# A change to a kernel

A Trainium2 kernel in raw Bass. Each change is traced through the code before it is run; then its result is given, and at the end why.

## The inputs

From the reference program:

~~~python
D_MODEL = 1024
BATCH = 1
SEQ = 512
DEPTH = 1
DEC_BATCH = 1
DEC_SEQ = 32
PAST_LEN = 256
CHUNK = 64
REC_BLOCK = CHUNK // 4
HG_HEADS = 4
HG_DK = 128
HG_DV = 128
GDN_HEADS = 4
GDN_DK = 128
GDN_DV = 128
CONV_W = 4
D_FF = -(-(8 * D_MODEL) // (3 * 256)) * 256
N_MOD = 6
EPS = 1e-6
HG_QK = HG_HEADS * HG_DK
HG_V = HG_HEADS * HG_DV
GDN_QK = GDN_HEADS * GDN_DK
GDN_V = GDN_HEADS * GDN_DV
CONV_CH = 2 * GDN_QK + GDN_V
IN_SIZES = (HG_QK, HG_QK, HG_V, HG_V, GDN_QK, GDN_QK, GDN_V, GDN_HEADS, GDN_HEADS, GDN_V, D_MODEL, D_MODEL)
D_IN = 2 * HG_QK + 2 * HG_V + 2 * GDN_QK + 2 * GDN_V + 2 * GDN_HEADS + 2 * D_MODEL
kernel_name = "hybrid_hgrn2_gdn_streaming_step"
_drawn_inputs = setup_inputs
def setup_inputs(seed: int = 0) -> dict:
    key = jax.random.key(seed)
    ks = jax.random.split(key, 24)
    nrm = lambda k, shape, scale: jax.random.normal(k, shape, jnp.float32) * scale
    dt = jnp.exp(jax.random.uniform(ks[15], (DEPTH, GDN_HEADS), jnp.float32, math.log(1e-3), math.log(1e-1)))
    return {
        "x_prompt": nrm(ks[0], (BATCH, SEQ, D_MODEL), 1.0),
        "x_sample": nrm(ks[1], (DEC_BATCH, DEC_SEQ, D_MODEL), 1.0),
        "state_hgrn": nrm(ks[2], (DEPTH, DEC_BATCH, HG_HEADS, HG_DK, HG_DV), 0.5),
        "state_gdn": nrm(ks[3], (DEPTH, DEC_BATCH, GDN_HEADS, GDN_DK, GDN_DV), 0.1),
        "state_conv": nrm(ks[4], (DEPTH, DEC_BATCH, CONV_W - 1, CONV_CH), 1.0),
        "c_prompt": nrm(ks[5], (BATCH, D_MODEL), 1.0),
        "c_sample": nrm(ks[6], (DEC_BATCH, D_MODEL), 1.0),
        "w_ada": nrm(ks[7], (DEPTH, D_MODEL, N_MOD * D_MODEL), 0.5 * D_MODEL ** -0.5),
        "b_ada": nrm(ks[8], (DEPTH, N_MOD * D_MODEL), 0.02),
        "norm_mix": 1.0 + nrm(ks[9], (DEPTH, D_MODEL), 0.02),
        "w_in": nrm(ks[10], (DEPTH, D_MODEL, D_IN), D_MODEL ** -0.5),
        "hg_lb": nrm(ks[11], (DEPTH, HG_QK), 1.0),
        "hg_norm": 1.0 + nrm(ks[12], (DEPTH, HG_DV), 0.02),
        "conv_w": nrm(ks[13], (DEPTH, CONV_W, CONV_CH), CONV_W ** -0.5),
        "gdn_a_log": jnp.log(jax.random.uniform(ks[14], (DEPTH, GDN_HEADS), jnp.float32, 1.0, 16.0)),
        "gdn_dt_bias": dt + jnp.log(-jnp.expm1(-dt)),
        "gdn_norm": 1.0 + nrm(ks[16], (DEPTH, GDN_DV), 0.02),
        "w_proj_a": nrm(ks[17], (DEPTH, HG_V, D_MODEL), HG_V ** -0.5),
        "w_proj_b": nrm(ks[18], (DEPTH, GDN_V, D_MODEL), GDN_V ** -0.5),
        "w_out": nrm(ks[19], (DEPTH, D_MODEL, D_MODEL), D_MODEL ** -0.5),
        "norm_ffn": 1.0 + nrm(ks[20], (DEPTH, D_MODEL), 0.02),
        "w_up": nrm(ks[21], (DEPTH, D_MODEL, 2 * D_FF), D_MODEL ** -0.5),
        "w_down": nrm(ks[22], (DEPTH, D_FF, D_MODEL), D_FF ** -0.5),
        "final_norm": 1.0 + nrm(ks[23], (D_MODEL,), 0.02),
    }
def setup_inputs(seed=0):
    import zlib
    import numpy as np
    out = dict(_drawn_inputs(seed))
    spreads = {}
    factors = {'state_hgrn': 4.965, 'hg_norm': 8.0, 'gdn_norm': 8.0, 'norm_ffn': 8.0, 'final_norm': 2.903}
    for name, (base, spread) in spreads.items():
        noise = np.random.default_rng([zlib.crc32(name.encode()), seed]).standard_normal(out[name].shape)
        drawn = base * np.exp(spread * noise) if base else spread * noise
        out[name] = jnp.asarray(drawn.astype(out[name].dtype))
    for name, factor in factors.items():
        out[name] = (out[name] * factor).astype(out[name].dtype)
    return out
~~~

## The kernel

This version passes the check below. Parts that the changes do not touch are left out, as marked.

~~~python
from contextlib import ExitStack
import numpy as np
import concourse.bass as bass
from concourse import mybir
F32 = mybir.dt.float32
F32R = mybir.dt.float32r
U32 = mybir.dt.uint32
ALU = mybir.AluOpType
ACT = mybir.ActivationFunctionType
P = 128
D = 1024
KD = D // P
SEQ, DEC = 512, 32
TOK = SEQ + DEC
HALF = TOK // 2
NH = 4
CONV_W = 4
D_FF = 2816
KF = D_FF // P
QUAD = 32
# ... lines 21 to 23 left out
N_CHUNK = SEQ // P
CHUNKS = N_CHUNK + 1
FILLS = [(0, 1), (2, 3), (4,)]
QSCALE = float(P) ** -0.5
EARLY = 4
THIRDS = [range(0, 3), range(3, 6), range(6, KD)]
# ... lines 30 to 45 stand in the diff
BETWEEN = [
    (('g_x', 0, 0), 1), (('g_y', 0, 2), 1), (('g_y', 0, 4), 4), (('g_y', 0, 6), 2), (('g_u', 0, 0), 3),
# ... lines 48 to 67 left out
ROW = TOK + 8
# ... lines 69 to 76 left out
    def __init__(self, w, nk, src, k0, group, first, last, m=P, cols=None):
        self.w, self.nk, self.src, self.k0, self.group = w, nk, src, k0, group
        self.first, self.last, self.m, self.cols = first, last, m, cols or m
def make_plan(t):
    jobs, groups, plan, quicks = [], [], [], []
    def tile(w, c0, m=P):
        return w[:, c0:c0 + m].rearrange("(k p) m -> p k m", p=P)
    def add(kind, arg, parts):
        g = len(groups)
        for n, part in enumerate(parts):
# ... lines 87 to 92 left out
        add(kind, arg, [dict(w=tile(t["w_in"], c0), nk=KD, src="h", k0=0)])
    def do(name, *arg):
        plan.append((name, *arg))
# ... lines 96 to 142 left out
        left = list(parts)
# ... lines 144 to 159 left out
        plan.extend(s for s in steps if s[0] not in ("job", "half"))
# ... lines 161 to 188 left out
    gagb = lambda: add("gagb", 0, [dict(w=t["w_in"][:, 3584:3584 + 2 * NH].rearrange("(k p) m -> p k m", p=P),
                                         nk=KD, src="h", k0=0, m=QUAD + NH, cols=2 * NH)])
# ... lines 191 to 250 left out
    for k, m, inside, after in (("b", EARLY - 1, O_ORDER[0:1], O_ORDER[1:3]), ("a", EARLY, O_ORDER[3:4], O_ORDER[4:6]),
                                ("b", EARLY, O_ORDER[6:7], O_ORDER[7:8])):
# ... lines 253 to 266 left out
    for m in range(KD):
        add("out", m, [dict(w=tile(t["w_out"], m * P), nk=KD, src="y", k0=0)])
    plan.insert(len(plan) - 1, ("split", len(jobs) + 1))
# ... lines 270 to 275 stand in the diff
        for c0 in (0, D_FF):
# ... lines 277 to 285 stand in the diff
            nxt = u + 1 if u < us[-1] else None
            for p in range(len(PRODUCTS)):
# ... lines 288 to 322 left out
            if nxt is not None:
                do("q_hi", nxt, 3)
                do("q_lo", nxt, 3)
# ... lines 326 to 328 left out
        do("q_alo", us[-1])
# ... lines 330 to 352 stand in the diff
        add("down", m, [dict(w=t["w_down"][k0 * P:(k0 + nk) * P, m * P:(m + 1) * P].rearrange("(k p) m -> p k m", p=P),
                             nk=nk, src="a", k0=k0) for k0, nk in ((PART, KD), (PART + KD, KF - PART - KD))])
# ... lines 355 to 360 left out
        plan.extend(s for s in steps if s[0] == "job")
# ... lines 362 to 371 left out
        while plan[at][0] not in stops:
# ... lines 373 to 393 left out
        if plan[n][0] in ("g_norm", "onorm"):
# ... lines 395 to 406 left out
    for before, count in BETWEEN:
        at = next(i for i, x in enumerate(plan) if key(x) == before)
# ... lines 409 to 430 left out
def build(nc, t, outs):
    jobs, groups, plan, quicks = make_plan(t)
# ... lines 433 to 441 left out
    for kind, _, _ in groups:
# ... lines 443 to 445 left out
    split = [i for i in range(len(jobs)) if i not in quick_at]
# ... lines 447 to 451 left out
    ending = len(groups) - 1
# ... lines 453 to 460 left out
    order = [nth(n) for n in range(len(plan))]
# ... lines 462 to 466 left out
    with ctx:
        def sb(name, shape, dt=F32):
            return ctx.enter_context(nc.sbuf_tensor(name, shape, dt))
        def sem(name):
            return ctx.enter_context(nc.semaphore(name))
# ... lines 472 to 479 left out
        mod = sb("mod", [P, 6 * KD, 2])
        gain = sb("gain", [P, 2, KD])
# ... lines 482 to 485 left out
        w_hi = sb("w_hi", [P, 2, KD, P], F32R)
        w_lo = sb("w_lo", [P, 2, KD, P], F32R)
        h_at = (nc.sbuf_base + 31) // 32 * 32
        h_hi = sb("h_hi", [P, KD, ROW], F32R)
        h_lo = sb("h_lo", [P, KD, ROW], F32R)
# ... lines 491 to 495 left out
        val = sb("val", [P, 2, TOK])
        base = (nc.sbuf_base + 31) // 32 * 32
        room = 229344 - base
        where = dict(rec=base, mix=base, ffn=base)
        def at(phase, name, shape, dt=F32, off=None):
            if off is None:
                off = where[phase]
                where[phase] = off + (int(np.prod(shape[1:])) * 4 + 31) // 32 * 32
                assert where[phase] <= base + room, (phase, name, where[phase] - base, room)
            return nc.alloc_sbuf_tensor_at(name, shape, dt, offset=off)
        row, tile = TOK * 4, CHUNKS * 2 * P * 4
        xT = at("rec", "xT", [P, KD, TOK])
# ... lines 508 to 522 left out
        S = at("rec", "S", [P, 3, 2, P])
# ... lines 524 to 580 left out
        where["mix"] += 2 * KD * row
        o_hi = at("mix", "o_hi", [P, 2 * NH, TOK], F32R)
        o_lo = at("mix", "o_lo", [P, 2 * NH, TOK], F32R)
        gate = at("mix", "gate", [P, 2, TOK])
        ya = at("mix", "ya", [P, 2, TOK])
# ... lines 586 to 591 stand in the diff
        x7_lo = at("ffn", "x7_lo", [P, 7, KP, HALF], F32R)
        x7 = at("ffn", "x7", [P, 7, KP, HALF], off=x7_at + 7 * KP * HALF * 4)
        ytok = at("ffn", "ytok", [P, CHUNKS, D], off=x7_at)
        sum_hi = at("ffn", "sum_hi", [P, 4, KP, P], F32R)
        sum_lo = at("ffn", "sum_lo", [P, 4, KP, P], F32R)
# ... lines 597 to 603 left out
        b12 = at("ffn", "b12", [P, KP, HALF], off=near + 2 * 2 * row)
        w_aside["ffn"] = (at("ffn", "up0_hi", [P, KD, P], F32R, off=near + 3 * 2 * row),
                          at("ffn", "up0_lo", [P, KD, P], F32R, off=near + 3 * 2 * row + KD * P * 4))
        ff_shift = at("ffn", "ff_shift", [P, 2, 2, 2])
        g_act = sq
        partial = nc.alloc_sbuf_tensor_at("partial", [P, 4, HALF], F32, offset=rn_at)
        def a_tile(m):
            j = m if m < PART else m - PART
            return a_near[:, j, :, :] if j < 5 else a_far[:, j - 5, :, :]
# ... lines 613 to 616 left out
        src = dict(h=(h_hi, h_lo), o=(o_hi, o_lo), y=(y_hi, y_lo), h2=(h_hi, h_lo))
# ... lines 618 to 628 left out
        G = ctx.enter_context(nc.psum_tensor("G", [P, 2, 2, 512], F32))
# ... lines 630 to 644 left out
        job_done = sem("job_done")
# ... lines 646 to 658 left out
        silu_done = sem("silu_done")
        rn_ready = sem("rn_ready")
        rn_used = sem("rn_used")
        val_ready = sem("val_ready")
        hi_ready = sem("hi_ready")
        lo_ready = sem("lo_ready")
# ... lines 665 to 693 left out
        x_scaled = sem("x_scaled")
        x_shifted = sem("x_shifted")
        x_summed = sem("x_summed")
        x7_hi_done = sem("x7_hi_done")
        x7_lo_done = sem("x7_lo_done")
        sum_ready = dict(pool=sem("sum_ready_pool"), dve=sem("sum_ready_dve"))
        q_hi_done = sem("q_hi_done")
        q_lo_done = sem("q_lo_done")
        q_done = sem("q_done")
        q_kept = sem("q_kept")
        q_out = sem("q_out")
# ... lines 705 to 718 left out
        def bc(ap, n):
            return ap.unsqueeze(len(ap.shape)).broadcast_to([*ap.shape, n])
        def mid(ap, n):
            return ap.unsqueeze(1).broadcast_to([ap.shape[0], n, ap.shape[1]])
        def slot_view(g):
            return G[:, g % 2, :, 0:HALF]
        def halves(ap):
            return ap.rearrange("p (n t) -> p n t", n=2)
        def wait_bank(eng, n):
            who, k = freed[n]
            eng.wait_ge(bank_user[who], k)
        def wait_slot(eng, g):
            who, k = slot_freed[g]
            eng.wait_ge(slot_user[who], k)
# ... lines 733 to 738 left out
        GROUPS = [slice(0, SEQ), slice(SEQ, TOK)]
# ... lines 740 to 748 left out
        def spot(*step):
            return plan.index(step)
# ... lines 751 to 767 left out
        groups_at = {(kind, arg): g for g, (kind, arg, _) in enumerate(groups)}
# ... lines 769 to 776 left out
            return pair if name[0] == "g" else 2 + pair
        run_first = {}
        for u, (i, m) in enumerate(quicks):
            run_first[u] = u if not u or quicks[u - 1][0] + 2 != i else run_first[u - 1]
        groups_before = {u: sum(x[0] == "evac" for x in plan[:plan.index(("q_mul", u, 0))]) for u in run_first.values()}
        run_ends = {groups_before[f]: max(u for u in run_first if run_first[u] == f) for f in groups_before}
        def q_bank(u, which):
            first = run_first[u]
            s = groups_before[first] % 2
            if which == "x":
                return G[:, (s + u - first) % 2, 0, 0:HALF]
            return G[:, s if which == "y" else 1 - s, 1, 0:HALF]
# ... lines 789 to 798 stand in the diff
            eng.wait_ge(sum_ready[who], len(own) * u + own.index(what) + 1)
        def sum_of(u, what):
# ... lines 801 to 803 left out
        def a_no(u):
            return 4 * KD + quicks[u][1]
# ... lines 806 to 849 left out
        for i, job in enumerate(jobs):
# ... lines 851 to 935 left out
        def _(act):
            steps = [0]
            pend = []
            seen = dict(conv=0, og=0, val=0)
# ... lines 940 to 948 left out
            def split_weights(i):
# ... lines 950 to 960 left out
                elif nth_ring[i] >= 2:
# ... lines 962 to 972 stand in the diff
                dst = pend.pop()
                act.wait_ge(cy_ready, seen["conv"])
                loaded[0] = "silu"
                act.activation(dst[:, 0:SEQ], cy[:, 0:SEQ], ACT.Silu)
                act.activation(dst[:, SEQ:TOK], cy[:, SMP:SMP + DEC], ACT.Silu).then_inc(conv_ready, 1)
            def rnorm(n, count):
                q, bank = norms[n], first_fill[n]
                dst = rn[:, q % 2, :]
                ln_exp_tables()
                if q >= 2:
                    act.wait_ge(rn_used, q - 1)
                for k, cols_ in enumerate(GROUPS):
                    act.wait_ge(fill_done, bank + k + 1)
                    act.activation(dst[:, cols_], R[:, (bank + k) % 4, 0:cols_.stop - cols_.start], ACT.Ln,
                                   bias=eps[:, 0:1], scale=1.0 / count).then_inc(bank_user["act"], 1)
                wait_bank(act, bank + 1)
                act.activation(dst, dst, ACT.Exp, scale=-0.5).then_inc(rn_ready, 1)
            def read_banks(n, k0, pieces, func=ACT.Copy, scale=1.0):
                for k, (dst, view) in enumerate(pieces):
                    act.wait_ge(fill_done, first_fill[n] + k0 + k + 1)
# ... lines 993 to 1006 left out
            for n, step in enumerate(plan):
                name, a = step[0], step[1:]
# ... lines 1009 to 1028 stand in the diff
                    hi = quick_weights(u, what)[0]
                    if what == "g":
                        wait_weights(act, i)
                        act.wait_ge(job_done, ring[nth_ring[i] - 2] + 1)
                        act.activation(hi, raw[:, i % RAW, :, :], ACT.Copy).then_inc(q_hi_done, 1)
                    elif what == "d":
# ... lines 1035 to 1037 left out
                        act.activation(hi, raw_block(u, 2, 2), ACT.Copy).then_inc(q_hi_done, 1)
                    else:
                        wait_sum(act, u, what)
                        act.activation(hi, w_sum[:, what - 1, :, :], ACT.Copy).then_inc(q_hi_done, 1)
                elif name == "q_read":
                    u, r = a
                    act.wait_ge(q_done, 7 * u + READS[r] + 1)
# ... lines 1045 to 1051 stand in the diff
                    act.wait_ge(q_out, 3 * u + (3, 1)[h])
                    loaded[0] = "silu"
                    x = q_halves(g_act[:, u % 2, :])[h]
                    act.activation(x, x, ACT.Silu).then_inc(q_silu_done, 1)
                elif name == "q_ahi":
                    v = a_no(a[0])
                    act.wait_ge(val_ready, v + 1)
                    act.activation(a_tile(quicks[a[0]][1])[:, 0, :], val[:, v % 2, :], ACT.Copy).then_inc(hi_ready, 1)
# ... lines 1060 to 1104 left out
                elif name == "h1":
                    act.wait_ge(gain_ready, a[0] + 1)
                    for k in (2 * a[0], 2 * a[0] + 1):
                        seen["val"] += 1
                        for g, cols_ in enumerate(GROUPS):
                            ins = act.activation(h_hi[:, k, cols_], xT[:, k, cols_], ACT.Identity,
                                                 bias=mod[:, k, g:g + 1], scale=gain[:, g, k:k + 1])
# ... lines 1112 to 1210 left out
                elif name == "evac":
                    g = a[0]
                    kind, arg, _ = groups[g]
# ... lines 1214 to 1240 left out
                    elif kind in ("hi", "hq"):
                        pair, h = arg
                        wait_group(act, g)
                        dst = inp[:, pair, h, :]
# ... lines 1245 to 1262 left out
                    elif kind == "gate":
                        k, m = (0, 1)[arg[0] == "b"], arg[1]
                        if m == 0:
                            wait_bank(act, last_bank[spot("g_o", 1, 3)])
# ... lines 1267 to 1269 left out
                        elif m > EARLY:
                            wait_slot(act, groups_at[("pa", "pb")[k], m - 1])
                        wait_group(act, g)
                        loaded[0] = "sigmoid"
                        act.activation(halves(gate_row(k, m)), slot_view(g), ACT.Sigmoid)\
                            .then_inc(slot_user["act"], 1)
                    elif kind == "pa":
                        if arg == 0:
# ... lines 1278 to 1284 stand in the diff
                        for grp, cols_ in enumerate(GROUPS):
# ... lines 1286 to 1296 stand in the diff
            later = []
            seen = dict(val=0, conv=0, u=0, s=0)
# ... lines 1299 to 1304 left out
            def split_weights(i):
                job = jobs[i]
                dve.wait_ge(w_hi_done, nth_split[i] + 1)
                if i == gab:
                    hi, lo = weights(i)
                    for q in range(2):
                        at_ = slice(q * QUAD, q * QUAD + NH)
                        ins = dve.tensor_tensor(lo[:, :, at_], raw[:, i % RAW, :, q * NH:(q + 1) * NH],
                                                hi[:, :, at_].bitcast(F32), ALU.subtract)
                    ins.then_inc(w_lo_done, 1)
                    return
                hi, lo = (w[:, 0:job.nk, 0:job.m] for w in weights(i))
                dve.tensor_tensor(lo, raw[:, i % RAW, 0:job.nk, 0:job.m], hi.bitcast(F32),
# ... lines 1318 to 1340 stand in the diff
            def bank(n, k):
                dve.wait_ge(fill_done, first_fill[n] + k + 1)
                return (first_fill[n] + k) % 4
            def copy_packed(n, dst, mask, lv):
# ... lines 1345 to 1366 left out
            for n, step in enumerate(plan):
                name, a = step[0], step[1:]
                if name in ("job", "duo", "split_next"):
                    if a[-1] == out0:
                        low_parts()
                    if follows.get(a[-1]) not in (None, *early) and (name == "split_next" or a[-1] not in woven):
# ... lines 1373 to 1401 stand in the diff
                    u, what = a
                    i = quicks[u][0]
# ... lines 1404 to 1409 left out
                    dve.tensor_tensor(w_sum[:, what - 1, :, :], *sum_of(u, what), ALU.add).then_inc(sum_ready["dve"], 1)
                elif name == "q_lo":
                    u, what = a
                    i = quicks[u][0]
                    hi, lo = quick_weights(u, what)
                    dve.wait_ge(q_hi_done, 6 * u + PREPARED.index(what) + 1)
                    if what in (1, 2):
                        wait_sum(dve, u, 2 * what)
                    x = raw[:, i % RAW, :, :] if what == "g" else raw_block(u, 2, 2) if what == "d" else w_sum[:, what - 1, :, :]
                    dve.tensor_tensor(lo, x, hi.bitcast(F32), ALU.subtract).then_inc(q_lo_done, 1)
                elif name == "q_c12":
                    u = a[0]
                    low_parts()
                    dve.wait_ge(q_done, 7 * u + 4)
                    dve.wait_ge(q_kept, 4 * u + 3)
                    dve.tensor_tensor(q_halves(g_act[:, u % 2, :])[1], q_bank(u, "y"), partial[:, 2, :], ALU.add)\
                        .then_inc(q_out, 1)
                elif name == "q_c22":
                    u = a[0]
                    dve.wait_ge(q_kept, 4 * u + 4)
                    dve.tensor_tensor(q_halves(val[:, a_no(u) % 2, :])[1], partial[:, 3, :], partial[:, 1, :], ALU.add)\
                        .then_inc(q_out, 1)
# ... lines 1432 to 1446 left out
                elif name == "q_alo":
                    v = a_no(a[0])
                    hi, lo = (a_tile(quicks[a[0]][1])[:, part, :] for part in range(2))
# ... lines 1450 to 1662 left out
                elif name in ("g_o", "h_o"):
# ... lines 1664 to 1674 left out
                    for h in range(2):
# ... lines 1676 to 1678 left out
                        else:
                            last = (c + 1) * P - 1 if c < N_CHUNK else TOK - 1
# ... lines 1681 to 1724 left out
                elif name == "ogate":
# ... lines 1726 to 1730 left out
                    wait_slot(dve, groups_at["og", hd])
                    dve.tensor_tensor(x, o[:, hd, :], og_row(hd), ALU.mult).then_inc(val_ready, 1)
                    low_parts(1)
                elif name == "last":
                    if a[0] == 0:
                        dve.wait_ge(half_done, 1)
                    else:
                        wait_group(dve, ending)
                    whole, spans = LAST[a[0]]
                    m = KD - 1
                    for grp, span in enumerate(spans):
                        start = span.start - whole.start
                        ins = dve.scalar_tensor_tensor(xT[:, m, span], G[:, ending % 2, a[0], start:start + span.stop - span.start],
                                                       mod[:, 5 * KD + m, grp:grp + 1], xT[:, m, span], ALU.mult, ALU.add)
                    link(ins)
                    span = whole
                    dve.tensor_tensor(sq[:, 0, span], xT[:, m, span], xT[:, m, span], ALU.mult).then_inc(acc_ready, 1)
                    if a[0] == 0:
                        dve.wait_ge(fill_done, last_bank[spot("y_t", m - 2)] + 1)
                    dve.tensor_scalar(val[:, m % 2, span], xT[:, m, span],
                                      vT[:, NA + VB["final"] + m:NA + VB["final"] + m + 1], None,
                                      ALU.mult).then_inc(yT_ready, 1)
                elif name == "tail":
                    dve.wait_ge(tok_rn, a[0] + 1)
                    wait_bank(dve, last_bank[spot("y_t", KD - 2)])
                    for c in TAIL[a[0]][::2]:
                        L = length(c)
                        dve.tensor_scalar(ytok[0:L, c, 0:D - P], ytok[0:L, c, 0:D - P], rn_tok[0:L, 2 * c:2 * c + 1], None,
                                          ALU.mult).then_inc(y_scaled["dve"], 1)
                elif name == "evac":
                    g = a[0]
                    kind, arg, _ = groups[g]
                    s = g % 2
                    done = slot_user["dve"]
                    if kind == "gagb":
                        wait_slot(dve, g)
                        dve.wait_ge(sp_log, 1)
                        dve.tensor_scalar(vec4[:, 3:4], vec4[:, 2:3], -1.0, None, ALU.mult)
                        ga = acc[0:NH, :]
                        dve.tensor_scalar(rows[:, 0, :], ga, vec4[:, 0:1], 0.0, ALU.add, ALU.max)
                        link(dve.tensor_scalar(rows[:, 1, :], ga, vec4[:, 0:1], None, ALU.add))
                        dve.scalar_tensor_tensor(rows[:, 1, :], rows[:, 0, :], -2.0, rows[:, 1, :], ALU.mult,
                                                 ALU.add).then_inc(x_rows, 1)
                    elif kind in ("pa", "pb"):
                        wait_group(dve, g)
                        k = 0 if kind == "pa" else 1
                        wait_slot(dve, groups_at["gate", ("ab"[k], arg)])
# ... lines 1778 to 1782 left out
                        if kind == "pa":
                            x = new_val(y_hi[:, arg, :], y_lo[:, arg, :])
                            dve.tensor_tensor(x, ya[:, 0, :], ya[:, 1, :], ALU.add).then_inc(val_ready, 1)
                    elif g != ending and kind in ("out", "down", "down_a"):
# ... lines 1787 to 1790 left out
                        for grp, half, inside, cols_ in PIECES:
                            ins = dve.scalar_tensor_tensor(xT[:, arg, cols_], G[:, s, half, inside],
                                                           mod[:, v * KD + arg, grp:grp + 1], xT[:, arg, cols_],
                                                           ALU.mult, ALU.add)
# ... lines 1795 to 1801 stand in the diff
                            ins.then_inc(val_ready, 1)
                        if kind != "down_a":
                            add_square(arg, 1 if kind == "out" else 2)
                        if kind == "out" and arg == KD - 1:
                            low_parts()
                        if kind == "down":
                            if arg >= 2:
                                dve.wait_ge(fill_done, last_bank[spot("y_t", arg - 2)] + 1)
# ... lines 1810 to 1812 left out
                    elif kind == "ffg":
                        if arg == 0:
                            mean_rn = rnorm(spot("sums"))
                        wait_group(dve, g)
                        dve.tensor_tensor(halves(g_act[:, arg % 2, :]), slot_view(g), halves(mean_rn), ALU.mult)
# ... lines 1818 to 1832 stand in the diff
            def fill(n, k, products):
# ... lines 1834 to 1839 left out
            def products(*parts, ks=None):
                for k in range(jobs[parts[0][0]].nk) if ks is None else ks:
                    for i, half in parts:
                        job = jobs[i]
                        cols_ = slice(HALF, TOK + 2 if job.src == "h2" else TOK) if half else slice(0, HALF)
                        if job.group == ending:
                            cols_ = LAST[half][0]
                        out = G[0:job.m, job.group % 2, half, 0:cols_.stop - cols_.start]
                        at = job.k0 + k
                        need = vals_before[job.src] + (O_ORDER.index(at) if job.src == "o" else at) + 1
                        if need > seen["lo"]:
                            pe.wait_ge(lo_ready, need)
                            seen["lo"] = need
                        wh, wl = (w[:, k, 0:job.m] for w in weights(i))
                        xh, xl = moving(job, k, cols_)
# ... lines 1855 to 1875 left out
            def wait_lv(pair, lv):
                wait_bank(pe, last_bank[spot("g_y", pair, lv)])
            pe.wait_ge(ident_in, 16)
            for n, step in enumerate(plan):
                name, a = step[0], step[1:]
                if name == "job":
                    i = a[0]
                    job = jobs[i]
                    g = job.group
                    if job.first and g >= 2:
                        wait_slot(pe, g - 2)
                        if g in run_ends:
                            pe.wait_ge(q_out, 3 * run_ends[g] + 1)
                        elif g - 1 in run_ends:
                            pe.wait_ge(val_ready, a_no(run_ends[g - 1]) + 1)
                    pe.wait_ge(w_lo_done, nth_split[i] + 1)
                    products((i, 0), ks=range(KD - 1) if i == out0 else THIRDS[0] if i in woven else None)
                elif name == "half":
                    if a[0] == out0:
                        products((a[0], 1), ks=range(KD - 1))
                        products((a[0], 0), (a[0], 1), ks=(KD - 1,))
                    else:
                        products((a[0], 1), ks=THIRDS[0] if a[0] in woven else None)
                elif name == "more":
                    products((a[0], a[1]), ks=THIRDS[a[2]])
                elif name == "q_mul":
                    u, p = a
                    first = run_first[u]
                    what, b = PRODUCTS[p]
                    bank = "xyxyxzx"[p]
                    if p == 0:
                        if u < first + 2:
                            wait_slot(pe, groups_before[first] - 2 + u - first)
                        else:
                            pe.wait_ge(val_ready, a_no(u - 2) + 1)
                    elif p == 1 and u > first:
                        pe.wait_ge(q_out, 3 * (u - 1) + 1)
                    elif p == 5:
                        if u == first:
                            wait_slot(pe, groups_before[first] - 1)
                        else:
                            pe.wait_ge(q_out, 3 * u)
                    if p in (2, 3, 4, 6):
# ... lines 1919 to 1925 stand in the diff
                    out = q_bank(u, bank)
                    for k in range(KP):
                        wh, wl = hi[:, k, :], lo[:, k, :]
# ... lines 1929 to 1940 left out
                elif name == "first_chunks":
                    wait_slot(pe, jobs[a[0]].group - 2)
# ... lines 1943 to 2169 left out
    low = np.stack([m[0:QUAD, 0:QUAD].T for m in levels[:LAST_SMALL + 1]], 1)
    low = np.tile(low, (P // QUAD, 1, 1)).astype(np.float32)
# ... lines 2172 to 2177 left out
    row = lambda *names: np.concatenate([x[n].reshape(-1, P) for n in names])
# ... lines 2179 to 2208 left out
~~~

## The check

Each version is built for the chip and then run in the instruction-level simulator with its race detector on. The run must end, and the outputs must be finite and agree with the reference within bounds. A version can fail by a data race, a semaphore race, a deadlock, NaN or inf, wrong values, a read of memory that it has not written, or a refusal by the build. The simulator fills memory that was never written with NaN and refuses most reads of bytes that still belong to an earlier tile.

## Change 1, to the kernel above

~~~diff
--- before.py
+++ after.py
@@ -30,16 +30,20 @@
 PACK = 2 * N_CHUNK
 LAST_SMALL = 4
 STAGES = 4
-PLAIN = 4
+PLAIN = 5
 PART = 10
 KP = KD // 2
 SUM_BY = {1: "pool", 2: "dve", 4: "dve", 3: "pool"}
 SUM_ORDER = (1, 2, 4, 3)
-PRODUCTS = (("g", 0), (1, 1), (2, 2), (4, 3), (3, 4), ("g", 5), ("d", 6))
 SUM_USED = {1: 2, 2: 3, 4: 4, 3: 5}
 READS = (0, 1, 2, 4)
 PREPARED = ("g", 1, 2, 4, 3, "d")
-B11, NT1, NT2, B22, T3, B21, T4 = range(7)
+T4, B11, NT1, NT2, B22, T3, B21 = range(7)
+B12 = 7
+NORMED = (B11, B12, B22, B21)
+SUMMED = (NT1, NT2, T3, T4)
+ROUNDED = (B11, NT1, B22, NT2, T3, B21, T4)
+PRODUCTS = (("g", B11), (1, NT1), (2, NT2), (4, B22), (3, T3), ("g", B21), ("d", T4))
 SUMS_AT = 4
 ADA_TILES = 4 * KD
 HK = D // 2
@@ -270,6 +274,7 @@
     def up(m):
         add("ffg", m, [dict(w=tile(t["w_up"], m * P), nk=KD, src="h2", k0=0)])
         add("ffu", m, [dict(w=tile(t["w_up"], D_FF + m * P), nk=KD, src="h2", k0=0)])
+        do("up_mul", m)
     def quick(m):
         u = len(quicks)
         quicks.append((len(jobs), m))
@@ -277,9 +282,9 @@
             jobs.append(Job(tile(t["w_up"], c0 + m * P), KD, "x7", 0, None, True, True))
         return u
     def prepare(u):
-        return [("q_add", u, 1), ("q_add", u, 2), ("q_hi", u, "g"), ("q_hi", u, 1), ("q_lo", u, "g"), ("q_hi", u, 2),
-                ("q_lo", u, 1), ("q_add", u, 4), ("q_hi", u, 4), ("q_lo", u, 2), ("q_add", u, 3), ("q_lo", u, 4),
-                ("q_hi", u, 3), ("q_lo", u, 3), ("q_hi", u, "d"), ("q_lo", u, "d")]
+        return [("q_add", u, 1), ("q_add", u, 2), ("q_hi", u, 1), ("q_lo", u, 1), ("q_hi", u, 2), ("q_add", u, 4)], \
+               [("q_hi", u, "g"), ("q_lo", u, "g"), ("q_lo", u, 2), ("q_hi", u, 4), ("q_add", u, 3)], \
+               [("q_lo", u, 4), ("q_hi", u, 3), ("q_lo", u, 3), ("q_hi", u, "d"), ("q_lo", u, "d")]
     def quick_run(ms):
         us = [quick(m) for m in ms]
         for u in us:
@@ -330,23 +335,39 @@
     def behind_step(step, *steps):
         at = plan.index(step) + 1
         plan[at:at] = steps
+    u0 = len(jobs)
     for n in range(2):
-        do("first_chunks", len(jobs) + n)
+        do("first_chunks", u0 + n)
+    do("split", u0 + 2)
     do("sums")
-    u0 = len(jobs)
+    for b in NORMED[:3]:
+        do("x_norm", b)
+    do("x_shift", B11)
     duo(lambda: up(0))
     for m in range(1, PLAIN):
         up(m)
-    behind_step(("duo", u0, u0 + 1), *[("x_norm", k) for k in (0, 2, 4, 6, 1, 3, 5, 7)])
-    behind_step(("half", u0 + 2), *[("x_sum", j) for j in (NT1, NT2, T3, T4)])
-    for i, blocks in ((3, (B11, NT1)), (4, (NT2,)), (5, (B22, T3)), (6, (B21, T4))):
-        behind_step(("half", u0 + i), *[(x, b) for b in blocks for x in ("x_hi", "x_lo")])
-    behind_step(("half", u0 + 7), *prepare(0))
+    first, last = u0 + 2, u0 + 2 * PLAIN - 1
+    later_mul = ("up_mul", 0)
+    plan.remove(later_mul)
+    behind_step(("duo", u0, u0 + 1), ("split_hi", first + 1))
+    behind_step(("half", first), ("split_lo", first + 1), ("x_norm", B21), ("x_shift", B12), later_mul)
+    behind_step(("half", first + 1), ("x_sum", NT1), ("x_hi", B11), ("x_shift", B22), ("x_lo", B11))
+    behind_step(("half", first + 2), ("x_sum", NT2), ("x_shift", B21), ("x_hi", NT1))
+    behind_step(("half", first + 3), ("x_sum", T3), ("x_lo", NT1), ("x_hi", B22), ("x_sum", T4), ("x_hi", NT2))
+    behind_step(("half", first + 4), ("x_lo", B22), ("x_hi", T3))
+    behind_step(("half", first + 5), ("x_lo", NT2), ("x_hi", B21), ("x_lo", T3))
+    behind_step(("half", first + 6), ("x_hi", T4), ("x_lo", B21))
+    sums, high, low = prepare(0)
+    behind_step(("half", last), ("x_lo", T4), *sums, *high)
+    plan.extend(low)
     quick_run(range(PLAIN, PART))
     for m in range(KD):
         add("down_a", m, [dict(w=t["w_down"][k0 * P:(k0 + nk) * P, m * P:(m + 1) * P].rearrange("(k p) m -> p k m", p=P),
-                               nk=nk, src="a", k0=k0) for k0, nk in ((0, PART - KD), (PART - KD, KD))])
-    behind_step(("half", len(jobs) - 2), *prepare(len(quicks)))
+                               nk=nk, src="a", k0=k0) for k0, nk in ((0, PART // 2), (PART // 2, PART // 2))])
+    sums, high, low = prepare(len(quicks))
+    behind_step(("half", len(jobs) - 2), *sums)
+    behind_step(("half", len(jobs) - 1), *high)
+    plan.extend(low)
     quick_run(range(PART, KF))
     for m in range(KD):
         mark = len(plan)
@@ -586,6 +607,7 @@
         assert where["mix"] == base + 36 * row
         y_hi = at("mix", "y_hi", [P, KD, TOK], F32R)
         y_lo = at("mix", "y_lo", [P, KD, TOK], F32R, off=base + KD * row)
+        xg = at("ffn", "xg", [P, KD, TOK], off=base + 2 * KD * row)
         where["ffn"] += KD * row
         x7_at = where["ffn"]
         x7_hi = at("ffn", "x7_hi", [P, 7, KP, HALF], F32R)
@@ -789,10 +811,8 @@
         def raw_block(u, i, j):
             at_ = (quicks[u][0] + i - 1) % RAW
             return raw[:, at_, j - 1:KD:2, :]
-        def x_places(k):
-            if k % 2:
-                return x7[:, B21, k // 2, :], x7[:, B22, k // 2, :]
-            return x7[:, B11, k // 2, :], b12[:, k // 2, :]
+        def x_block(b):
+            return b12[:, :, :] if b == B12 else x7[:, b, :, :]
         def wait_sum(eng, u, what):
             who = SUM_BY[what]
             own = [s for s in SUM_ORDER if SUM_BY[s] == who]
@@ -962,11 +982,11 @@
                     act.wait_ge(job_done, ring[nth_ring[i] - 2] + 1)
                 act.activation(weights(i)[0][:, 0:job.nk, 0:job.m], raw[:, i % RAW, 0:job.nk, 0:job.m],
                                ACT.Copy).then_inc(w_hi_done, 1)
-            def split_val(dst):
+            def split_val(dst, src=None):
                 v = seen["val"]
                 seen["val"] += 1
                 act.wait_ge(val_ready, v + 1)
-                act.activation(dst, val[:, v % 2, :], ACT.Copy).then_inc(hi_ready, 1)
+                act.activation(dst, val[:, v % 2, :] if src is None else src, ACT.Copy).then_inc(hi_ready, 1)
             def conv_silu():
                 if not pend:
                     return
@@ -1009,20 +1029,27 @@
                 if name in ("job", "duo", "split_next"):
                     if follows.get(a[-1]) not in (None, *early) and (name == "split_next" or a[-1] not in woven):
                         split_weights(follows[a[-1]])
-                elif name == "x_norm":
-                    k = a[0]
-                    act.wait_ge(x_scaled, order[n] + 1)
-                    left, right = x_places(k)
-                    for dst, g in ((left, 0), (right[:, 0:SEQ - HALF], 0), (right[:, SEQ - HALF:HALF], 1)):
-                        ins = act.activation(dst, dst, ACT.Identity, bias=mod[:, 3 * KD + k, g:g + 1])
+                elif name == "x_shift":
+                    b = a[0]
+                    act.wait_ge(x_scaled, NORMED.index(b) + 1)
+                    x = x_block(b)
+                    for j in range(KP):
+                        k = 2 * j + (b in (B21, B22))
+                        for g, cols_ in ((0, slice(0, SEQ - HALF)), (1, slice(SEQ - HALF, HALF))) \
+                                if b in (B12, B22) else ((0, slice(0, HALF)),):
+                            ins = act.activation(x[:, j, cols_], x[:, j, cols_], ACT.Identity, bias=mod[:, 3 * KD + k, g:g + 1])
                     ins.then_inc(x_shifted, 1)
                 elif name == "x_hi":
                     b = a[0]
-                    if b in (NT1, NT2, T3, T4):
-                        act.wait_ge(x_summed, (NT1, NT2, T3, T4).index(b) + 1)
+                    if b in SUMMED:
+                        act.wait_ge(x_summed, SUMMED.index(b) + 1)
                     else:
-                        act.wait_ge(x_shifted, KD)
+                        act.wait_ge(x_shifted, NORMED.index(b) + 1)
+                    if b not in (T4, B11, NT1, NT2):
+                        act.wait_ge(x_scaled, len(NORMED))
                     act.activation(x7_hi[:, b, :, :], x7[:, b, :, :], ACT.Copy).then_inc(x7_hi_done, 1)
+                elif name == "up_mul":
+                    split_val(a_tile(a[0])[:, 0, :])
                 elif name == "q_hi":
                     u, what = a
                     i = quicks[u][0]
@@ -1045,7 +1072,7 @@
                     if u:
                         act.wait_ge(q_out, 3 * (u - 1) + (3, 2, 1, 2)[r])
                     else:
-                        act.wait_ge(val_ready, a_no(0))
+                        wait_slot(act, groups_before[0] - 1)
                     act.activation(partial[:, r, :], q_bank(u, "y" if r == 1 else "x"), ACT.Copy).then_inc(q_kept, 1)
                 elif name == "q_silu":
                     u, h = a
@@ -1278,7 +1305,7 @@
                             act.wait_ge(state_out, 32 * len(units))
                         split_val(y_hi[:, arg, :])
                     elif kind == "out":
-                        split_val(h_hi[:, arg, 0:TOK])
+                        split_val(h_hi[:, arg, 0:TOK], xg[:, arg, :])
                     elif kind == "ffg":
                         wait_slot(act, g)
                         loaded[0] = "silu"
@@ -1286,11 +1313,6 @@
                             x = g_act[:, arg % 2, cols_]
                             ins = act.activation(x, x, ACT.Silu, bias=ff_shift[:, 0, arg % 2, grp:grp + 1])
                         ins.then_inc(silu_done, 1)
-                    elif kind == "ffu":
-                        v = seen["val"]
-                        seen["val"] += 1
-                        act.wait_ge(val_ready, v + 1)
-                        act.activation(a_tile(arg)[:, 0, :], val[:, v % 2, :], ACT.Copy).then_inc(hi_ready, 1)
         @block.vector
         def _(dve):
             steps = [0]
@@ -1318,23 +1340,23 @@
                                   ALU.subtract).then_inc(w_lo_done, 1)
             def low_parts(keep=0):
                 while len(later) > keep:
-                    v, hi, lo, shift = later.pop(0)
+                    v, hi, lo, shift, x = later.pop(0)
                     dve.wait_ge(hi_ready, v + 1)
                     if shift is None:
-                        ins = dve.tensor_tensor(lo, val[:, v % 2, :], hi.bitcast(F32), ALU.subtract)
+                        ins = dve.tensor_tensor(lo, x, hi.bitcast(F32), ALU.subtract)
                     else:
                         for g, cols_ in enumerate(GROUPS):
                             ins = dve.scalar_tensor_tensor(lo[:, cols_], val[:, v % 2, cols_], shift[:, g:g + 1],
                                                            hi[:, cols_].bitcast(F32), ALU.add, ALU.subtract)
                     ins.then_inc(lo_ready, 1)
-            def new_val(hi, lo, shift=None):
+            def new_val(hi, lo, shift=None, x=None):
                 v = seen["val"]
                 seen["val"] += 1
                 low_parts(1)
                 if v >= 2:
                     dve.wait_ge(lo_ready, v - 1)
-                later.append((v, hi, lo, shift))
-                return val[:, v % 2, :]
+                later.append((v, hi, lo, shift, val[:, v % 2, :] if x is None else x))
+                return later[-1][-1]
             def rnorm(n):
                 dve.wait_ge(rn_ready, norms[n] + 1)
                 return rn[:, norms[n] % 2, :]
@@ -1373,29 +1395,23 @@
                         split_weights(follows[a[-1]])
                     low_parts()
                 elif name == "x_norm":
-                    k = a[0]
-                    mean_rn = rnorm(spot("sums"))
-                    left, right = x_places(k)
-                    for dst, g, cols_ in ((left, 0, slice(0, HALF)), (right[:, 0:SEQ - HALF], 0, slice(HALF, SEQ)),
-                                          (right[:, SEQ - HALF:HALF], 1, slice(SEQ, TOK))):
-                        ins = dve.scalar_tensor_tensor(dst, xT[:, k, cols_], gain[:, g, k:k + 1], mean_rn[:, cols_],
-                                                       ALU.mult, ALU.mult)
-                    ins.then_inc(x_scaled, 1)
+                    b = a[0]
+                    cols_ = slice(HALF, TOK) if b in (B12, B22) else slice(0, HALF)
+                    dve.tensor_tensor(x_block(b), xg[:, int(b in (B21, B22)):KD:2, cols_],
+                                      mid(rnorm(spot("sums"))[:, cols_], KP), ALU.mult).then_inc(x_scaled, 1)
                 elif name == "x_sum":
                     j = a[0]
-                    dve.wait_ge(x_shifted, KP if j == NT1 else KD)
-                    if j == NT1:
-                        ins = dve.tensor_tensor(x7[:, j, :, :], x7[:, B11, :, :], b12[:, :, :], ALU.subtract)
-                    elif j == T3:
-                        ins = dve.tensor_tensor(x7[:, j, :, :], x7[:, B22, :, :], b12[:, :, :], ALU.subtract)
+                    dve.wait_ge(x_shifted, (2, 3, 3, 4)[SUMMED.index(j)])
+                    if j in (NT1, T3):
+                        ins = dve.tensor_tensor(x_block(j), x_block(B11 if j == NT1 else B22), x_block(B12), ALU.subtract)
                     else:
                         dve.wait_ge(x_summed, 1 if j == NT2 else 2)
-                        ins = dve.scalar_tensor_tensor(x7[:, j, :, :], x7[:, NT1 if j == NT2 else NT2, :, :], -1.0,
-                                                       x7[:, B22 if j == NT2 else B21, :, :], ALU.mult, ALU.subtract)
+                        ins = dve.scalar_tensor_tensor(x_block(j), x_block(NT1 if j == NT2 else NT2), -1.0,
+                                                       x_block(B22 if j == NT2 else B21), ALU.mult, ALU.subtract)
                     ins.then_inc(x_summed, 1)
                 elif name == "x_lo":
                     b = a[0]
-                    dve.wait_ge(x7_hi_done, b + 1)
+                    dve.wait_ge(x7_hi_done, ROUNDED.index(b) + 1)
                     dve.tensor_tensor(x7_lo[:, b, :, :], x7[:, b, :, :], x7_hi[:, b, :, :].bitcast(F32), ALU.subtract)\
                         .then_inc(x7_lo_done, 1)
                 elif name == "q_add" and SUM_BY[a[1]] == "dve":
@@ -1795,7 +1811,7 @@
                         ins.then_inc(done, 1)
                         wait_slot(dve, g)
                         if kind == "out":
-                            x = new_val(h_hi[:, arg, 0:TOK], h_lo[:, arg, 0:TOK])
+                            x = new_val(h_hi[:, arg, 0:TOK], h_lo[:, arg, 0:TOK], x=xg[:, arg, :])
                             for grp, cols_ in enumerate(GROUPS):
                                 ins = dve.tensor_scalar(x[:, cols_], xT[:, arg, cols_], gain[:, grp, arg:arg + 1], None,
                                                         ALU.mult)
@@ -1818,15 +1834,23 @@
                         dve.tensor_copy(ff_shift[:, 0, arg % 2, :], G[:, s, 1, HALF:HALF + 2]).then_inc(done, 1)
                     elif kind == "ffu":
                         wait_group(dve, g)
-                        x = new_val(*(a_tile(arg)[:, part, :] for part in range(2)))
-                        dve.tensor_tensor(halves(x), slot_view(g), halves(mean_rn), ALU.mult)
+                        v = seen["val"]
+                        seen["val"] += 1
+                        low_parts()
+                        dve.wait_ge(lo_ready, v - 1)
+                        dve.tensor_tensor(halves(val[:, v % 2, :]), slot_view(g), halves(mean_rn), ALU.mult)
                         dve.tensor_copy(ff_shift[:, 1, arg % 2, :], G[:, s, 1, HALF:HALF + 2]).then_inc(done, 1)
-                        wait_slot(dve, g)
-                        dve.wait_ge(silu_done, arg + 1)
-                        for grp, cols_ in enumerate(GROUPS):
-                            ins = dve.scalar_tensor_tensor(x[:, cols_], x[:, cols_], ff_shift[:, 1, arg % 2, grp:grp + 1],
-                                                           g_act[:, arg % 2, cols_], ALU.add, ALU.mult)
-                        ins.then_inc(val_ready, 1)
+                elif name == "up_mul":
+                    m = a[0]
+                    v = seen["val"] - 1
+                    x = val[:, v % 2, :]
+                    wait_slot(dve, groups_at["ffu", m])
+                    dve.wait_ge(silu_done, m + 1)
+                    for grp, cols_ in enumerate(GROUPS):
+                        ins = dve.scalar_tensor_tensor(x[:, cols_], x[:, cols_], ff_shift[:, 1, m % 2, grp:grp + 1],
+                                                       g_act[:, m % 2, cols_], ALU.add, ALU.mult)
+                    ins.then_inc(val_ready, 1)
+                    later.append((v, *(a_tile(m)[:, part, :] for part in range(2)), None, x))
         @block.tensor
         def _(pe):
             seen = dict(s=0, lo=0)
@@ -1919,7 +1943,7 @@
                         pe.wait_ge(q_kept, 4 * u + {2: 1, 3: 2, 4: 3, 6: 4}[p])
                     pe.wait_ge(q_lo_done, 6 * u + PREPARED.index(what) + 1)
                     if u == 0:
-                        pe.wait_ge(x7_lo_done, b + 1)
+                        pe.wait_ge(x7_lo_done, ROUNDED.index(b) + 1)
                     hi, lo = quick_weights(u, what)
                     if what == "g":
                         hi, lo = (w[:, p // 5:KD:2, :] for w in (hi, lo))
~~~

### Trace

1. The diff in order.
 - Constants: `PLAIN` goes 4→5; product numbers, `NORMED`, `SUMMED`, `ROUNDED` and `PRODUCTS` are redefined. `PREPARED` stays as context.
 - Plan: `up_mul` is split off `ffu`; `prepare` returns three lists in a new order; the x steps are rescheduled; `down_a` parts become 5+5.
 - Memory: `xg` is added, [P, 8, 544] at `base + 16*row`.
 - ACT: `split_val` gains a source; `x_shift` and the `x_hi` waits change; the first `q_read` waits on a slot; the `ffu` branch goes.
 - DVE: `low_parts` and `new_val` carry x; `x_norm`, `x_sum`, `x_lo`, `out`, `ffu` and `up_mul` change.
 - PE: `x7_lo_done` is counted through `ROUNDED`.

2. Does `xg` land on live bytes? With row = 2176, `xg` covers rows 16..24 from `base`. `o_hi` starts after `where["mix"] += 2 * KD * row`, so it has rows 16..24 as well; the assert at 36 rows agrees (16+8+8+2+2). The first write of `xg` is in the evac of `out` 0, after `wait_group`. TensorE finishes matmuls in program order (the Trainium skill, TensorE page), and the `out` matmuls need y from `pa` and `pb`, so the reads of `o_hi` are over. This one closes.

3. Does `xg` meet the x7 buffers? One block is 4*272*4 = 4352 bytes, two rows. `x7_hi` begins at row 8: T4 8..10, B11 10..12, NT1 12..14, NT2 14..16, B22 16..18, T3 18..20, B21 20..22. The last three lie on `xg`, and `if b not in (T4, B11, NT1, NT2): act.wait_ge(x_scaled, len(NORMED))` holds exactly those until all four `x_norm` are done. `x7` and `x7_lo` share rows 22..36; only T4 (22..24) meets `xg`, and its writer, `x_sum` T4, waits for `x_shifted` 4, which follows the fourth `x_norm`. Closed by those two waits.

4. Are the x counters in step with the plan? `x_norm` goes B11, B12, B22, then B21 behind half `first`. `x_shift` goes B11, B12, B22, B21, the order of `NORMED`. `x_sum` goes NT1, NT2, T3, T4, with needs 2, 3, 3, 4. `x_hi` goes B11, NT1, B22+NT2, T3, B21, T4; `x_lo` goes B11, NT1, B22, NT2+T3, B21, T4. Both equal `ROUNDED`. In-place `x_lo` follows every `x_sum` reading its block: NT1 is read at `first+2` and overwritten at `first+3`; NT2 is read at `first+3` and overwritten at `first+5`. No gap here.

5. Shapes in `x_norm`: `xg[:, 0 or 1:8:2, cols_]` is [P, 4, 272], `mid(..., KP)` is [P, 4, 272], and the block is [P, 4, 272], all in SBUF. Odd k go to B21 and B22 as before; the group split at 240 is kept in `x_shift`. Legal and consistent.

6. Does `up_mul` keep the val numbering? `ffu` takes v, and `up_mul` uses `seen["val"] - 1`. The moved `("up_mul", 0)` sits behind half `first`, before `ffu` 1 takes the next v. ACT's `split_val` waits for `val_ready` v+1; `later` then gets the low part. For m=4, v=36; `q_c12` calls `low_parts()` before quick values pass. `g_act` slot 0 is read by `up_mul` 4 and reused by quick 0, whose first printed writer `q_c12` is a later DVE step. Some writers are left out and decide nothing here.

7. The first `q_read` writes `partial`, placed at `rn_at`. Its wait becomes `wait_slot(act, groups_before[0] - 1)`, the slot of `ffu` 4, raised by the `tensor_copy` after the last read of `mean_rn`. That closes the overlap. `split_hi` and `split_lo` handlers are not printed; nothing is concluded from them.

8. Does the new `prepare` order agree with `PREPARED = ("g", 1, 2, 4, 3, "d")`? Its users: `dve.wait_ge(q_hi_done, 6 * u + PREPARED.index(what) + 1)` and `pe.wait_ge(q_lo_done, 6 * u + PREPARED.index(what) + 1)`. The old list issued `q_hi` as g, 1, 2, 4, 3, d and `q_lo` likewise. The new lists concatenated, `*sums, *high`, then `low`, give `q_hi` as 1, 2, g, 4, 3, d and `q_lo` as 1, g, 2, 4, 3, d.

9. Values for u=0. ACT raises `q_hi_done` to 1 for product 1, 2 for 2, and 3 for "g". DVE:
 - `q_lo` 1 waits for 2: met after `q_hi` 2, more than needed.
 - `q_add` 4 follows, with no wait on `q_hi_done`.
 - `q_lo` "g" waits for 0+0+1 = 1: already met, while `q_hi` "g" raises the count to 3.
 - `q_lo` 2 waits for 3, enough.
 So `dve.tensor_tensor(lo, x, hi.bitcast(F32), ALU.subtract)` for "g" reads `hi` of "g" with no wait on the ACT copy `act.activation(hi, raw[:, i % RAW, :, :], ACT.Copy)` that writes it.

10. Could another wait cover it? Between `q_lo` 1 and `q_lo` "g" the DVE has only `q_add` 4. The `wait_sum` inside `q_lo` is for what in (1, 2) only and concerns sums. The ACT stream goes straight from `q_hi` 2 to `q_hi` "g", so the two run side by side. Engines are ordered only by semaphores (the Trainium skill, architecture page). Nothing printed orders them.

11. The PE side. `PRODUCTS[0]` is ("g", B11), with wait `q_lo_done` ≥ 1. The first increment now comes from `q_lo` 1, so the PE can start on lo of "g" before `q_lo` "g" has written it; `x7_lo_done` 1 was met long before. Product 1 waits for 2, which covers both. The same holds for the first quick of the second run, where `prepare(len(quicks))` is used; its first count is 6u+1. For quicks in mid-run the order sits in partly left-out lines.

12. Deadlock? `q_lo` 1 needs `q_hi` 2, which needs DVE's earlier `q_add` 2; it is issued before. `q_add` keeps 1, 2, 4, 3 as in `SUM_ORDER`. All printed waits look backward in the plan. `down_a` at 5+5 keeps nk ≤ 8.

13. Weighing: the address reuse and x counters hold; the counter table for quick weights no longer matches the order of issue. An ACT write and DVE read of "g" hi, and a DVE write and PE read of "g" lo, are left unordered whatever the schedule. Stale values could follow, but the race detector should meet the unordered access first. The forecast is a data race.

Verdict before the run: it fails with a data race (chance of passing: 7 in 100).

### Result

The version failed with a data race.

~~~text
RaceCondition: Single-core race (core 0)
READ(w_hi) without proper synchronization with prior op WRITE(w_hi) which is Activation instruction #489, but this READ is only synchronized with Activation instructions through #488.
Prior Instruction I-1879 : ACT Activation wait:S[job_done]>=82 out=[dt.float32r@w_hi_set+1024:[[2048, 128], [1, 1024]]] in=[dt.float32@raw_set+3072:[[4096, 128], [1, 1024]], 0, 1, 0] func=ActivationFunctionType.Copy  update:S[q_hi_done]++1
Current Instruction I-4204 : DVE TensorTensor wait:S[q_hi_done]>=1 out=[dt.float32r@w_lo_set+1024:[[2048, 128], [1, 1024]]] in=[dt.float32@raw_set+3072:[[4096, 128], [1, 1024]], dt.float32@w_hi_set+1024:[[2048, 128], [1, 1024]]] op=AluOpType.subtract  update:S[q_lo_done]++1
~~~

## Trying a fix

Step 9 found it: DVE I-4204, `q_lo` "g", waits `q_hi_done>=1`, while ACT I-1879 (#489) writes its `w_hi`; step 11's PE wait is the same slip. "g" must lead both lists; editing `PREPARED` instead could break mid-run quicks, whose order is likely still "g" first.

~~~diff
--- before.py
+++ after.py
@@ -283,6 +283,7 @@
         return u
     def prepare(u):
-        return [("q_add", u, 1), ("q_add", u, 2), ("q_hi", u, 1), ("q_lo", u, 1), ("q_hi", u, 2), ("q_add", u, 4)], \
-               [("q_hi", u, "g"), ("q_lo", u, "g"), ("q_lo", u, 2), ("q_hi", u, 4), ("q_add", u, 3)], \
+        return [("q_add", u, 1), ("q_add", u, 2), ("q_hi", u, "g"), ("q_hi", u, 1), ("q_lo", u, "g"), ("q_lo", u, 1),
+                ("q_hi", u, 2), ("q_add", u, 4)], \
+               [("q_lo", u, 2), ("q_hi", u, 4), ("q_add", u, 3)], \
                [("q_lo", u, 4), ("q_hi", u, 3), ("q_lo", u, 3), ("q_hi", u, "d"), ("q_lo", u, "d")]
     def quick_run(ms):
~~~

Both engines now issue g, 1, 2, 4, 3, d, so each `PREPARED` count names its own write, for ACT to DVE and for DVE to PE, at the start of both runs. The new risk is the `job_done` wait of `q_hi` "g", now one half earlier in the second run; the passing version had it there too. A second fault hidden in the new x steps or left-out handlers remains possible. Chance of passing: 80 in 100.

The patched version failed with a data race.

~~~text
PsumBankConflict: PSUM bank conflict (core 0): DVE READ(G) and the earlier PE WRITE(G) both use PSUM bank 2, partitions 0-31, and nothing orders them: the earlier instruction is PE instruction #5729 and engine DVE is only synchronized with PE instructions through #5725. Two engines may not access one 2048-byte PSUM bank within the same 32-partition quadrant at the same time, reads included and whether or not their bytes overlap (here partitions 0-127 on PE and 0-127 on DVE): the bank is one single-ported RAM per partition and the hardware does not arbitrate. On trn2 the NEFF runs to completion and NRT reports TRAINIUM_NC_ERROR_TYPE_PSUM_COLLISION (NRT_EXEC_COMPLETED_WITH_ERR, code 1004), a colliding read can return corrupted data and a colliding Activation or DVE write is mostly dropped; measured for every pairing of a PE write, an Activation read or write and a DVE read or write in one block, clean across quadrants and across banks. Order the two with a semaphore wait, or put them on different banks. (neuron-cc's scheduler fences such pairs, in a pass concourse does not run; Tile se
~~~

### A second try, on top of the first

The first fault is gone; a hidden one shows. DVE reads `G` bank 2 synchronized through PE #5725, while PE #5729 writes it. Bank 2 is `G[:, 1, 0]`, a place of `q_bank` "x". `PLAIN = 5` leaves `quick_run(range(PLAIN, PART))` five quicks, not six. By `(s + u - first) % 2` the last quick's x bank is now in slot `s`, which the next group, `down_a` 0, takes. That group waits only for `q_out` `3 * run_ends[g] + 1`, the read of y by `q_c12`; the wait for the last `val_ready` is left to `g - 1 in run_ends`. The conflicting read is likely the left-out last x read of quick 4. After an odd run the first group needs that `val_ready` too. Renaming banks instead would disturb the other waits.

~~~diff
--- before.py
+++ after.py
@@ -1912,4 +1912,6 @@
                         if g in run_ends:
                             pe.wait_ge(q_out, 3 * run_ends[g] + 1)
+                            if (run_ends[g] - run_first[run_ends[g]]) % 2 == 0:
+                                pe.wait_ge(val_ready, a_no(run_ends[g]) + 1)
                         elif g - 1 in run_ends:
                             pe.wait_ge(val_ready, a_no(run_ends[g - 1]) + 1)
~~~

The last quick's `val_ready` should follow every DVE read of its product banks, so `down_a` 0 can no longer write x early; the run of twelve keeps its old wait. The wait points backward if the final quick steps stand before the first `down_a` job, as the printed `do("q_alo", us[-1])` suggests. A left-out reordering could turn it into a deadlock, and another parity slip may remain hidden. Chance of passing: 77 in 100.

The patched version passed the check.

The run confirms that both patches together meet the check; the first was also run without the second and failed, the second was never run without the first, and no chip ran the patched version. They cure both faults. "That group waits only for `q_out`" is false: `wait_slot(pe, g - 2)` comes first, though it does not cover the quicks. The last x read, its place before the last `val_ready`, and the mid-run order were guessed at left-out lines. Given up are the later `q_hi` "g" and the start of `down_a` 0 before DVE has raised `val_ready` for quick 4.

## Why change 1 failed

The rule of the first fault is in the code: a count names the n-th increment issued, not an operand. Before the change one list issued both kinds of step in the order of `PREPARED`, which kept DVE from reading a high part, and the matmuls from reading a low part, before it was written. Nothing else orders these engines here, so a chip could subtract stale high parts too (not run).

The rule of the second fault: where buffers alternate, the length of a run decides which one its last user holds, so the wait at the handover must cover that user. With an even run the last x bank lay in the slot of the second group after the run, which already waits for `val_ready`. The Trainium skill's PSUM page says two engines on one bank and quadrant at once collide, with wrong data possible.

The trace in hindsight. Steps 8 and 9 decided the first fault. The second was missed: step 1 notes `PLAIN` going from 4 to 5, but no step follows it into the number of quicks and the banks that they leave to `down_a`. Step 12 is false in "All printed waits look backward in the plan": `q_lo` 1 waits for `q_hi_done` 2, raised by `q_hi` 2, the next entry of `sums`. No deadlock comes of that pair, since `q_hi` 2 needs only `q_add` 2, issued earlier on DVE. Step 11's fault, lo of "g" read by the matmul after `q_lo_done` 1, was reported by no run; the patched version lacks it, since `q_lo` "g" now raises the first count. Step 3's starting row 8 and step 7's group numbering lean partly on left-out lines; the pass of the patched version speaks against a fault there.

To carry over. When a change reorders steps that increment a counting semaphore, write out the new issue order of each producer and recount every wait computed from an index table, on every engine that uses that table. When it changes the length of a run over alternating buffers, work out again which buffer the last member holds and who takes it next.
